# A change to a kernel

A Trainium2 kernel in raw Bass for eight cores. Each change is traced through the code before it is run; then its result is given, and at the end why.

## The inputs

From the reference program:

~~~python
D_MODEL = 1024
BATCH = 8
SEQ = 8192
DEPTH = 2
DEC_BATCH = 32
DEC_SEQ = 64
PAST_LEN = 4096
CHUNK = 64
MLP_CHUNK = 128
HEAD_DIM = 64
D_A = 512
N_HEADS_A = D_A // HEAD_DIM
D_B = 256
POOL_WINDOWS = (2, 4, 8, 16)
N_POOL_GROUPS = len(POOL_WINDOWS)
POOL_GROUP_DIM = D_B // N_POOL_GROUPS
POOL_STATE = max(POOL_WINDOWS) - 1
D_C = 256
N_HEADS_C = D_C // HEAD_DIM
CONV_W = 3
D_MIX = D_A + D_B + D_C
D_IN = 2 * D_A + D_B + 3 * D_C
D_FF = -(-8 * D_MODEL // (3 * 256)) * 256
ALPHA = (2 * DEPTH) ** 0.25
BETA = (8 * DEPTH) ** -0.25
LN_EPS = 1e-5
kernel_name = 'hybrid_stream_gmlp_pool_shortconv_step'
def setup_inputs(seed: int = 0) -> dict:
    key = jax.random.key(seed)
    ks = jax.random.split(key, 24)
    f32 = jnp.float32
    nrm = lambda k, shp, sc: jax.random.normal(k, shp, f32) * sc
    return {
        'x_prompt': nrm(ks[0], (BATCH, SEQ, D_MODEL), 1.0),
        'x_sample': nrm(ks[1], (DEC_BATCH, DEC_SEQ, D_MODEL), 1.0),
        'state_pool': nrm(ks[2], (DEPTH, DEC_BATCH, POOL_STATE, D_B), 1.0),
        'state_conv': nrm(ks[3], (DEPTH, DEC_BATCH, CONV_W - 1, D_C), 1.0),
        'ln_mix_g': 1.0 + nrm(ks[4], (DEPTH, D_MODEL), 0.02),
        'ln_mix_b': nrm(ks[5], (DEPTH, D_MODEL), 0.02),
        'w_in': nrm(ks[6], (DEPTH, D_MODEL, D_IN), D_MODEL ** -0.5),
        'v_norm_g': 1.0 + nrm(ks[7], (DEPTH, D_A), 0.02),
        'v_norm_b': nrm(ks[8], (DEPTH, D_A), 0.02),
        'w_spatial': nrm(ks[9], (DEPTH, N_HEADS_A, MLP_CHUNK, MLP_CHUNK), MLP_CHUNK ** -0.5),
        'b_spatial': 1.0 + nrm(ks[10], (DEPTH, N_HEADS_A, MLP_CHUNK), 0.02),
        'w_pool': nrm(ks[11], (DEPTH, N_POOL_GROUPS, POOL_GROUP_DIM, POOL_GROUP_DIM), POOL_GROUP_DIM ** -0.5),
        'pool_scale': 1.0 + nrm(ks[12], (DEPTH, D_B), 0.1),
        'conv_w': nrm(ks[13], (DEPTH, CONV_W, D_C), CONV_W ** -0.5),
        'w_out': nrm(ks[14], (DEPTH, D_MIX, D_MODEL), BETA * D_MIX ** -0.5),
        'ln_ffn_g': 1.0 + nrm(ks[15], (DEPTH, D_MODEL), 0.02),
        'ln_ffn_b': nrm(ks[16], (DEPTH, D_MODEL), 0.02),
        'w_gate': nrm(ks[17], (DEPTH, D_MODEL, D_FF), D_MODEL ** -0.5),
        'w_up': nrm(ks[18], (DEPTH, D_MODEL, D_FF), D_MODEL ** -0.5),
        'w_down': nrm(ks[19], (DEPTH, D_FF, D_MODEL), BETA * D_FF ** -0.5),
    }
~~~

## The kernel

This version passes the check below. Parts that the changes do not touch are left out, as marked.

~~~python
import collections
import contextlib
import numpy as np
import concourse.bass as bass
import concourse.mybir as mybir
from concourse.bass_utils import run_bass_kernel_spmd
F32 = mybir.dt.float32
BF16 = mybir.dt.bfloat16
F16 = mybir.dt.float16
AF = mybir.ActivationFunctionType
ALU = mybir.AluOpType
D = 1024
DFF = 2816
NK = 8
# ... lines 15 to 36 left out
class Sched:
# ... lines 38 to 44 left out
    def add(self, eng, fn, reads=(), writes=(), dma_chan=None):
        op = _Op(eng, fn, dma_chan is not None, dma_chan)
        op.idx = self.n
        self.n += 1
        deps = {}
        res = self.res
        def dep(o, raw):
            if (not o.is_dma) and (not op.is_dma) and o.eng == op.eng and op.eng == "pe":
                return
            deps[o.idx] = o
        for k in reads:
            st = res.get(k)
            if st is None:
                st = res[k] = [{}, {}]
            for o in st[0].values():
                dep(o, True)
        for k in writes:
            st = res.get(k)
            if st is None:
                st = res[k] = [{}, {}]
            for o in st[1].values():
                dep(o, False)
            for o in st[0].values():
                dep(o, False)
        tok = ("dma", dma_chan) if op.is_dma else eng
        for k in reads:
            res[k][1][tok] = op
        for k in writes:
            st = res[k]
            if st[1]:
                st[0] = {tok: op}
                st[1] = {}
            else:
                st[0][tok] = op
        op.deps = list(deps.values())
        if op.is_dma:
            c = self.chan_count.get(dma_chan, 0) + 1
            self.chan_count[dma_chan] = c
            op.sig = c
        self.ops[eng].append(op)
        return op
    def _plan_waits(self):
# ... lines 87 to 89 left out
        for op in allops:
            Ke = K[op.eng]
            need = {}
            for d in op.deps:
# ... lines 94 to 98 left out
                if cur is None or cur[0] < val:
# ... lines 100 to 125 left out
    def emit(self, final_wait_eng="sp"):
# ... lines 127 to 139 left out
        chans = sorted(self.chan_count.keys(), key=str)
        with contextlib.ExitStack() as st:
            esem = {e: st.enter_context(nc.semaphore("s_" + e)) for e in self.ENGS}
            csem = {}
            for i, c in enumerate(chans):
# ... lines 145 to 170 left out
class Bg:
# ... lines 172 to 175 left out
    def add(self, task):
        self.tasks.append(task)
    def _step(self):
        task = self.tasks[0]
        kind, cost, fn = task.steps.pop(0)
        if fn is not None:
# ... lines 182 to 209 left out
class Ring:
    def __init__(self, seq, slots, issue):
        self.seq, self.issue = seq, issue
        self.free = collections.deque(slots)
# ... lines 214 to 216 left out
    def fill(self):
# ... lines 218 to 222 left out
        if self.heir is not None and self.at == len(self.seq):
# ... lines 224 to 256 left out
class View:
    def __init__(self, group, which, after):
        self.group, self.which, self.after = group, which, after
# ... lines 260 to 262 left out
    def done(self):
        g = self.group
        low = min(g.at)
        if self.after is not None:
            self.after(g.ring.live[g.at[self.which] - low])
# ... lines 268 to 272 left out
        self.ring, self.at = ring, [0] * n
def shared_views(ring, n, after):
    g = Group(ring, n)
    return [View(g, i, after[i] if i < len(after) else None) for i in range(n)]
class Slot:
    def __init__(self, ap, keys, name, lasting):
        self.ap, self.keys, self.name, self.lasting = ap, keys, name, lasting
def build(npt):
    nc = bass.Bass("TRN2", target_bir_lowering=False)
    def din(name, shape):
        return nc.dram_tensor(name, shape, F32, kind="ExternalInput").ap()
    def dout(name, shape):
        return nc.dram_tensor(name, shape, F32, kind="ExternalOutput").ap()
    xp = din("xp", [npt, 128, NK, 512])
    xs = din("xs", [128, NK, 256])
    spool = din("spool", [2, 128, 2, 60])
    sconv = din("sconv", [2, 128, 2, 8])
    pvec = din("pvec", [128, 2 * P_LAYER])
    vrow = din("vrow", [2, 2, 512])
    wpk = din("wpk", [2, NUNIT, 128, 2048])
    wst = din("wst", [2, 128, 8, 128])
    bsp = din("bsp", [2, 2, 4, 128])
    wpl = din("wpl", [2, 64, 4, 64])
    cst = din("cst", [128, 34])
    yp = dout("yp", [npt, 128, NK, 512])
    ys = dout("ys", [128, NK, 256])
    o_pool_p = dout("o_pool_p", [2, 128, 2, 15])
    o_pool_s = dout("o_pool_s", [2, 128, 2, 60])
    o_conv_p = dout("o_conv_p", [2, 128, 2, 2])
# ... lines 302 to 308 stand in the diff
    xsreg = sb("xsreg", [128, 6144], BF16)
    big = sb("big", [128, 22528], BF16)
    xrA = sb("xrA", [128, NK, 512], F32)
    xrB = sb("xrB", [128, NK, 512], F32)
    xtA = sb("xtA", [128, NK, 512], BF16)
    xtB = sb("xtB", [128, NK, 512], BF16)
    vn = sb("vn", [128, 4, 512], BF16)
    xbuf = sb("xbuf", [128, 2, 528], F32)
    zscr = sb("zscr", [128, 2, 528], F32)
    zbuf = sb("zbuf", [128, 2, 516], F32)
    ybuf = sb("ybuf", [128, 2, 512], F32)
    cat = sb("cat", [128, NK, 512], BF16)
    sscr = sb("sscr", [128, 2, 512], F32)
    S1b = sb("S1", [128, 2, 512], F32)
    S2b = sb("S2", [128, 2, 512], F32)
    sq = sb("sq", [128, 2, 512], F32)
    shl = sb("shl", [128, 4, 512], BF16)
    mu = sb("mu", [128, 512], F32)
    rsd = sb("rsd", [128, 512], F32)
    wsT0 = sb("wsT0", [128, 16, 128], BF16)
    bmat0 = sb("bmat0", [128, 8, 128], F32)
    ones = sb("ones", [128, 128], BF16)
    cst_sb = sb("cst_sb", [128, 34], F32)
    pv = sb("pv", [128, 2 * P_LAYER], F32)
    av = sb("av", [128, 2 * P_LAYER], F32)
    a0 = sb("a0", [128, 2], F32)
    epst = sb("epst", [128, 1], F32)
    cbp = sb("cbp", [128, 3, 8], F32)
    cbh = sb("cbh", [128, 2, 4], BF16)
# ... lines 338 to 352 left out
    xrS = xsreg[:, 0:4096].bitcast(F32).rearrange("p (d t) -> p d t", d=NK)
    xtS = xsreg[:, 4096:6144].rearrange("p (d t) -> p d t", d=NK)
# ... lines 355 to 359 left out
    catB = big[:, O_CB:O_CB + 4096].rearrange("p (k t) -> p k t", k=NK)
# ... lines 361 to 371 left out
    S = Sched(nc)
    bg = Bg()
    st = {"pr": 0, "ln": None, "par": 0, "sc": 0, "tb": 0, "sg": 0, "s1": None, "late": None, "xs": None, "s3": None, "gu": None, "owner": [None, None]}
    held_banks = set()
    bank_age = list(range(8))
    def alloc1():
        b = next(b for b in bank_age if b not in held_banks)
        bank_age.remove(b)
        bank_age.append(b)
        return b
    def let_go(b):
        held_banks.discard(b)
        bank_age.remove(b)
        bank_age.append(b)
    def PS(b):
        return ("ps", b)
    class Tile:
        def __init__(self, kind, t, xr, xt, name):
            self.kind, self.t, self.xr, self.xt, self.name = kind, t, xr, xt, name
            self.T = 256 if kind == "s" else 512
            self.nch = self.T // 128
            self.xin = xs if kind == "s" else xp[t]
            self.yout = ys if kind == "s" else yp[t]
            self.task = None
            self.cat = catB if name == "B" and t == 1 else cat
        def CT(self, k):
            return G(O_CB + k * 512, O_CB + (k + 1) * 512) if self.cat is catB else [("cat", k)]
        def XR(self, d):
            return ("xr", self.name, d)
        def XT(self, k):
            return ("xt", self.name, k)
# ... lines 403 to 411 stand in the diff
    gcat = [cat[:, i:i + 2, :].rearrange("p a b -> p (a b)").bitcast(F32).rearrange("p (n c) -> p n c", n=2) for i in (4, 6)]
    gvn = [vn[:, i:i + 2, :].rearrange("p a b -> p (a b)").bitcast(F32).rearrange("p (n c) -> p n c", n=2) for i in (0, 2)]
    GCK = [[("cat", i), ("cat", i + 1)] for i in (4, 6)]
    GVK = [[("vn", i), ("vn", i + 1)] for i in (0, 2)]
    def pdma(fn, reads=(), writes=(), eng="sp"):
        st["pr"] += 1
        return S.add(eng, fn, reads=list(reads), writes=list(writes), dma_chan=("pr", st["pr"]))
    slots = [Slot(ring[:, i, :], [("ring", i)], i, True) for i in range(10)]
    start_slot = Slot(big[:, 15360:17408], G(15360, 17408), "e", False)
    late_slots = [Slot(xsreg[:, 0:2048], [SM.XR(d) for d in range(4)], 10, True),
                  Slot(xsreg[:, 2048:4096], [SM.XR(d) for d in range(4, 8)], 11, True),
                  Slot(xsreg[:, 4096:6144], [SM.XT(d) for d in range(8)], 12, True)]
    out_slots = [Slot(big[:, i * 2048:(i + 1) * 2048], G(i * 2048, (i + 1) * 2048), "o%d" % i, False) for i in range(4)]
    def cast_load(unit, slot):
        l, ui = unit
        S.add("pool", lambda e: e.dma_start(out=slot.ap, in_=wpk[l, ui]), writes=slot.keys, dma_chan=("cw", slot.name))
    def write_back(unit, slot):
        l, ui = unit
        S.add("sp", lambda e: e.dma_start(out=wbf[l, ui, :, 0:2048], in_=slot.ap), reads=slot.keys,
              writes=[("wbf", l, ui)], dma_chan=("wb", slot.name))
    def ring_load(unit, slot):
        kind, l, ui = unit
        if kind == "m":
            S.add("sp", lambda e: e.dma_start(out=slot.ap, in_=wbf[l, ui, :, 0:2048]), reads=[("wbf", l, ui)], writes=slot.keys,
                  dma_chan=("w", slot.name))
        elif kind == "g":
            pr, q = ui
            a, b = 2 * q, min(2 * q + 2, 7)
            S.add("sp", lambda e: e.dma_start(out=slot.ap[:, 0:(b - a) * 1024].rearrange("p (q c) -> p q c", c=1024), in_=wgu[l, pr, :, a:b, :]),
                  reads=[("wgu", l, pr, x, n) for x in range(a, b) for n in range(2)], writes=slot.keys, dma_chan=("w", slot.name))
        else:
            a, b = 16 * ui, min(16 * ui + 16, NDN)
            S.add("sp", lambda e: e.dma_start(out=slot.ap[:, 0:(b - a) * 128], in_=wdn[l, :, a * 128:b * 128]),
                  reads=[("wdn", l, q) for q in range(a, b)], writes=slot.keys, dma_chan=("w", slot.name))
# ... lines 446 to 448 left out
    def prep(unit, slot):
# ... lines 450 to 458 left out
        sub(H[2], Q[1], Q[0], tk, slot.keys)
        sub(H[0], Q[3], H[2], tk, slot.keys + tk)
        sub(H[1], Q[3], Q[1], tk, slot.keys)
        sub(H[3], Q[2], H[0], tk, slot.keys + tk)
        runs = []
        for i, (n, k) in enumerate(c4):
# ... lines 465 to 468 left out
        for r, (n, k0, i0, cnt) in enumerate(runs):
            c0 = (n % 2) * 1408 + k0 * 128
            for part, (p0, p1), src, rk in (("t", (1, 4), raw[:, 0:1536].rearrange("p (q c) -> p q c", q=3), tk),
                                            ("u", (5, 6), raw[:, 1536:2048].rearrange("p (q c) -> p q c", q=1), tk),
                                            ("b", (4, 7), slot.ap[:, 1024:2048].rearrange("p (q c) -> p q c", q=2), slot.keys),
                                            ("a", (0, 1), slot.ap[:, 0:512].rearrange("p (q c) -> p q c", q=1), slot.keys)):
# ... lines 475 to 482 left out
    def prep_pair(unit, slot):
        l, ui = unit
        pr, n = divmod(ui - U_GU - PAIR0, 2)
# ... lines 486 to 491 left out
        sub(H[2], Q[2], Q[0], slot.keys)
        sub(H[0], Q[3], H[2], slot.keys + tk)
        sub(H[1], Q[3], Q[2], slot.keys)
        sub(H[3], Q[1], H[0], slot.keys + tk)
        quads = slot.ap.rearrange("p (q c) -> p q c", q=4)
        rows = raw.rearrange("p (q c) -> p q c", q=4)
        for part, (p0, p1, step), src, rk in (("t", (1, 4, 1), rows[:, 0:3, :], tk), ("u", (5, 6, 1), rows[:, 3:4, :], tk),
                                              ("b", (4, 7, 2), quads[:, 1::2, :], slot.keys), ("a", (0, 1, 1), quads[:, 0:1, :], slot.keys)):
            ch = ("pt", buf, part, 0) if part in "tu" else ("pb", slot.name, part, 0)
            S.add("sp", lambda e, src=src, p0=p0, p1=p1, step=step: e.dma_start(
                out=wgu[l, pr, :, p0:p1:step, n * 512:(n + 1) * 512], in_=src), reads=rk,
                writes=[("wgu", l, pr, p, n) for p in range(p0, p1, step)], dma_chan=ch)
    def paired(ui):
        return U_GU + PAIR0 <= ui < U_GU + PAIR0 + GP
# ... lines 506 to 513 left out
    def load_xt(tl, ks=range(0, NK, 2)):
        for k in ks:
            S.add("pool", lambda e, k=k: e.dma_start(out=tl.xt[:, k:k + 2, :], in_=tl.xin[:, k:k + 2, :]),
                  writes=[tl.XT(k), tl.XT(k + 1)], dma_chan=("xt", tl.name, k))
    def load_xr(tl, after=()):
        for k in range(0, NK, 2):
            S.add("sp", lambda e, k=k: e.dma_start(out=tl.xr[:, k:k + 2, :], in_=tl.xin[:, k:k + 2, :]),
                  reads=list(after), writes=[tl.XR(k), tl.XR(k + 1)], dma_chan=("xr", tl.name, k))
# ... lines 522 to 536 left out
    sring = Ring(s_seq, slots + [start_slot], cast_load)
    order = steady_order(npt, GP)
    seq, plan = [], []
    def take(units):
        at = len(seq)
        seq.extend(units)
        return list(range(at, len(seq)))
    def dn_units(l, p):
        return [("d", l, j) for j in range(-(-22 * p // 16), -(-22 * (p + 1) // 16))]
    def pair_units(l, ps=range(GP // 2)):
        return [("g", l, (p, q)) for p in ps for q in range(4)]
    for o in order:
        l = o[2]
        if o[0] == "in":
            plan.append([take(("m", l, u) for u in range(U_V0, U_OUT))])
        elif o[0] == "out":
            plan.append([take(("m", l, u) for u in range(U_OUT, U_GU))])
        elif o[0] == "gu":
            plan.append([take(pair_units(l) if o[3] == 0 else [("m", l, U_GU + f) for f in GU_ORDER[o[3]:o[4]]])])
        else:
            pd, pg = [], []
            for p in range(14):
                pd += take(dn_units(l, p))
                if o[3] is not None:
                    pg += take(pair_units(o[3][1], [j for j, g in enumerate(DN_GAPS) if g == p]))
            plan.append([pd, pg])
    mring = Pool(seq, ring_load)
    def load_wst(l):
        S.add("pool", lambda e: e.dma_start(out=wsT0[:, 8 * l:8 * l + 8, :], in_=wst[l]), writes=[("wsT", l)], dma_chan=("ws", l, 0))
    def load_wst1(l):
        for gg in range(2):
# ... lines 568 to 598 stand in the diff
        pdma(lambda e, gg=gg: e.dma_start(out=ybuf[gg * 64:(gg + 1) * 64, 0, :].rearrange("p (a b) -> p a b", a=4)[:, :, gg * 64:(gg + 1) * 64],
                                          in_=wpl[gg]), reads=[("ybuf", 0)], writes=[("wpl", gg)])
    def load_state(l):
        S.add("sp", lambda e: e.dma_start(out=stin[:], in_=spool[l]), writes=["stin"], dma_chan="si1")
        S.add("sp", lambda e: e.dma_start(out=stin2[:], in_=sconv[l]), writes=["stin2"], dma_chan="si2")
        for i in range(2):
            S.add("sp", lambda e, i=i: e.dma_start(out=sscr[:, i, :], in_=vrow[l, i:i + 1, :].broadcast_to([128, 512])),
                  writes=[("sscr", i)], dma_chan=("svr", i))
    def load_bm(l):
        for hh in range(2):
            pr = slice(hh * 64, (hh + 1) * 64)
            pdma(lambda e, hh=hh, pr=pr: e.dma_start(
                out=bmat0[pr, 4 * l:4 * l + 4, :], in_=bsp[l, hh].unsqueeze(0).broadcast_to([64, 4, 128])), writes=[("bm0", l, hh)])
            for half in range(2):
                pdma(lambda e, hh=hh, pr=pr, half=half: e.dma_start(
# ... lines 614 to 624 stand in the diff
        S.add("dve", lambda e, li=li, sc=sc: e.tensor_scalar(out=wpT[:, li, :], in0=ybuf[:, 0, li * 128:(li + 1) * 128], scalar1=sc, scalar2=None,
                                                             op0=ALU.mult), reads=["pv", ("ybuf", 0), ("wpl", 0), ("wpl", 1)], writes=K_WP)
    def bias_sums():
        for i, c in enumerate((8, P_GF + 8, P_LAYER + 8)):
            av8 = av[:, c:c + 8]
            S.add("dve", lambda e, i=i, a=av8: e.tensor_tensor(out=cbp[:, i, 0:4], in0=a[:, 0:4], in1=a[:, 4:8], op=ALU.add), reads=["av"], writes=["cbp"])
        for w in (2, 1):
            S.add("dve", lambda e, w=w: e.tensor_tensor(out=cbp[:, :, 0:w], in0=cbp[:, :, 0:w], in1=cbp[:, :, w:2 * w], op=ALU.add), reads=["cbp"], writes=["cbp"])
        S.add("dve", lambda e: e.tensor_copy(out=cbh[:, 0, 0:3], in_=cbp[:, :, 0]), reads=["cbp"], writes=["cbh"])
        S.add("dve", lambda e: e.tensor_tensor(out=cbh[:, 1, 0:3], in0=cbp[:, :, 0], in1=cbh[:, 0, 0:3], op=ALU.subtract), reads=["cbp", "cbh"], writes=["cbh"])
    def bias_totals():
        b = alloc1()
        for q in range(2):
            S.add("pe", lambda e, q=q: e.matmul(ps[:, b, 0:3], lhsT=ones[:], rhs=cbh[:, q, 0:3], start=(q == 0), stop=(q == 1)),
                  reads=["ones", "cbh"], writes=[PS(b)])
        S.add("act", lambda e: e.activation(out=cb[:, 0:3], in_=ps[:, b, 0:3], func=AF.Copy, scale=1.0 / D), reads=[PS(b)], writes=["cb"])
    def bias_total(which, l):
        if which == "mix" and l == 0:
            return a0[:, 1:2], "a0"
        i = 2 * l if which == "ffn" else 1
        return cb[:, i:i + 1], "cb"
    def bm_of(l, var):
        return (bmat1 if var else bmat0), (K_BM1 if var else [("bm", l, 0)])
    def bm_loads(l, var):
        return [("bm1", l, hh, half) for hh in range(2) for half in range(2)] if var else [("bm0", l, hh) for hh in range(2)]
    def clear_ws(l):
        S.add("dve", lambda e: e.memset(wsT0[64:128, 8 * l:8 * l + 8, 0:64], 0.0), writes=WS(l, 0))
    def fold_v_bias(l, var):
# ... lines 653 to 671 left out
    def accx(tl, which, l, d, src, rk, lo=0, hi=None):
        ag, _, key = residual(which, l)
        xr = tl.xr[:, d, lo:tl.T if hi is None else hi]
        S.add("dve", lambda e: e.scalar_tensor_tensor(out=xr, in0=xr, scalar=ag(d), in1=src, op0=ALU.mult, op1=ALU.add),
              reads=rk + [tl.XR(d), key], writes=[tl.XR(d)])
    def flush(only=None):
        if st["late"] is not None and (only is None or st["late"] is only):
            st["late"]()
            st["late"] = None
    def stats(tl, which, l, d, first):
        T = tl.T
        _, ab, key = residual(which, l)
        xr = tl.xr[:, d, 0:T]
        par = st["par"]
        S1, S2, k1, k2 = S1b[:, par, 0:T], S2b[:, par, 0:T], ("S1", par), ("S2", par)
        if first:
            owner = st["owner"][par]
            if owner is not None:
# ... lines 690 to 693 left out
        S.add("act", lambda e: e.activation(out=o2, in_=xr, func=AF.Square, bias=ab(d)), reads=[tl.XR(d), key], writes=[ko])
        flush()
        if first:
            st["s1"] = (xr, tl.XR(d))
        else:
            other, ok = st["s1"] or (S1, k1)
            st["s1"] = None
            S.add("pool", lambda e: e.tensor_tensor(out=S1, in0=other, in1=xr, op=ALU.add), reads=[tl.XR(d), ok], writes=[k1])
# ... lines 702 to 705 left out
    def ln_task(tl, which, l):
        T = tl.T
# ... lines 708 to 715 left out
        def split(i):
            src, sk = (S1b[:, par, 0:T], ("S1", par)) if i == 0 else (S2b[:, par, 0:T], ("S2", par))
            def f():
                S.add("act", lambda e: e.copy(out=shl[:, 2 * i, 0:T], in_=src), reads=[sk], writes=[("shl", 2 * i)])
# ... lines 720 to 735 left out
        def norm(d):
            xr = tl.xr[:, d, 0:T]
            g = pv[:, g0 + d:g0 + d + 1]
            b_ = pv[:, g0 + 8 + d:g0 + 8 + d + 1]
            def f():
                S.add("dve", lambda e: e.scalar_tensor_tensor(out=xr, in0=xr, scalar=ab(d), in1=mu[:, 0:T], op0=ALU.add, op1=ALU.subtract),
                      reads=[tl.XR(d), key, "mu"], writes=[tl.XR(d)])
                S.add("dve", lambda e: e.tensor_tensor(out=xr, in0=xr, in1=rsd[:, 0:T], op=ALU.mult), reads=[tl.XR(d), "rsd"], writes=[tl.XR(d)])
                if final:
                    S.add("act", lambda e: e.activation(out=xr, in_=xr, func=AF.Identity, scale=g, bias=b_), reads=[tl.XR(d), "pv"], writes=[tl.XR(d)])
                    if d % 2:
                        S.add("sp", lambda e: e.dma_start(out=tl.yout[:, d - 1:d + 1, :], in_=tl.xr[:, d - 1:d + 1, 0:T]),
                              reads=[tl.XR(d - 1), tl.XR(d)], dma_chan=("xr", tl.name, d - 1))
                else:
                    S.add("act", lambda e: e.activation(out=tl.xt[:, d, 0:T], in_=xr, func=AF.Identity, scale=g, bias=b_),
                          reads=[tl.XR(d), "pv"], writes=[tl.XT(d)])
# ... lines 752 to 755 left out
        steps += [("d", 1.35, norm(d)) for d in range(NK)]
        if final and tl.kind == "p" and tl.t + 2 < npt:
            steps += [("t", 4.0 if tl.t else 9.0, None), ("d", 0.0, lambda: load_xr(P[tl.t + 2]))]
# ... lines 759 to 764 left out
    def stage_in(tl, l, W):
        sample = tl.kind == "s"
        T, nch = tl.T, tl.nch
# ... lines 768 to 781 left out
        def v_part(c, kc):
            u, b = u0 if kc < 4 else u1, vb[c]
            S.add("pe", lambda e: e.matmul(
                ps[:, b, :], lhsT=tl.xt[:, kc, c * 128:(c + 1) * 128], rhs=u.ap[:, (kc % 4) * 512:(kc % 4 + 1) * 512],
                start=(kc == 0), stop=(kc == 7)), reads=[tl.XT(kc)] + u.keys, writes=[PS(b)])
        for kc in range(6):
            for c in range(nch):
                v_part(c, kc)
            if kc % 2:
                yield 0.43 * nch, 0.0
        for c in range(nch):
# ... lines 793 to 797 left out
            yield 0.43, 0.9
        W.done()
        W.done()
        if tl is P[0] and l == 0:
# ... lines 802 to 825 left out
        if sample:
            for j in range(2):
                S.add("act", lambda e, j=j: e.copy(out=xbuf[:, j, 0:LP].rearrange("p (s q) -> p s q", s=4)[:, :, 0:15],
                                                   in_=stin[:, j, :].rearrange("p (s q) -> p s q", s=4)), reads=["stin"], writes=[("xbuf", j)])
                S.add("act", lambda e, j=j: e.copy(out=zbuf[:, j, 0:LC].rearrange("p (s q) -> p s q", s=4)[:, :, 0:2],
                                                   in_=stin2[:, j, :].rearrange("p (s q) -> p s q", s=4)), reads=["stin2"], writes=[("zbuf", j)])
        else:
            S.add("act", lambda e: e.copy(out=xbuf[:, :, 0:15], in_=ptail[:, l, :, :]), reads=["ptail%d" % l], writes=[("xbuf", 0), ("xbuf", 1)])
            S.add("act", lambda e: e.copy(out=zbuf[:, :, 0:2], in_=ctail[:, l, :, :]), reads=["ctail%d" % l], writes=[("zbuf", 0), ("zbuf", 1)])
        def fm_group(j):
            u = W.unit(0)
            b = alloc1()
            for kc in range(NK):
                S.add("pe", lambda e, kc=kc, b=b, w=u.ap: e.matmul(ps[:, b, 0:T], lhsT=w[:, kc * 256 + j * 128:kc * 256 + (j + 1) * 128],
                                                                   rhs=tl.xt[:, kc, 0:T], start=(kc == 0), stop=(kc == 7)),
                      reads=[tl.XT(kc)] + u.keys, writes=[PS(b)])
            return b
        dt = 1.73 * T / 512
        A, B = zscr[:, 0, :], zscr[:, 1, :]
        AK, BK = ("zscr", 0), ("zscr", 1)
        LO, HI, ALL = slice(0, 64), slice(64, 128), slice(0, 128)
        def pool_sums(j):
            X, XK = xbuf[:, j, :], ("xbuf", j)
            def add(o, ok, i, ik, at, sh, pr=ALL):
                S.add("pool", lambda e: e.tensor_tensor(out=o[pr, at:LP], in0=i[pr, at:LP], in1=i[pr, at - sh:LP - sh], op=ALU.add),
                      reads=[ik], writes=[ok])
            add(A, AK, X, XK, 1, 1)
            if j == 0:
                add(B, BK, A, AK, 3, 2, HI)
            else:
                add(B, BK, A, AK, 3, 2)
                add(A, AK, B, BK, 7, 4)
                add(B, BK, A, AK, 15, 8, HI)
        def pool_diff(j):
            X, XK = xbuf[:, j, :], ("xbuf", j)
            for pr, src, sk in ((LO, A, AK), (HI, B, BK)):
# ... lines 862 to 871 left out
        for j in range(2):
            b = fm_group(j)
            S.add("act", lambda e, j=j, b=b: e.copy(out=xb_valid(j), in_=seg(ps[:, b, 0:T])), reads=[PS(b)], writes=[("xbuf", j)])
            yield dt, 0.0
        pool_sums(0)
        W.done()
        if sample:
            for j in range(2):
                S.add("act", lambda e, j=j: e.copy(out=sto[:, j, :].rearrange("p (s q) -> p s q", s=4), in_=xb_valid(j)[:, :, 49:64]),
                      reads=[("xbuf", j)], writes=["sto"])
            S.add("sp", lambda e: e.dma_start(out=o_pool_s[l], in_=sto[:]), reads=["sto"], dma_chan="so1")
        else:
            S.add("act", lambda e: e.copy(out=ptail[:, l, :, :], in_=xbuf[:, :, T:T + 15]), reads=[("xbuf", 0), ("xbuf", 1)], writes=["ptail%d" % l])
            if tl.t == npt - 1:
                S.add("sp", lambda e: e.dma_start(out=o_pool_p[l], in_=ptail[:, l, :, :]), reads=["ptail%d" % l], dma_chan="so3")
        for j in range(2):
            b = fm_group(j)
            S.add("act", lambda e, j=j, b=b: e.copy(out=z_valid(j), in_=seg(ps[:, b, 0:T])), reads=[PS(b)], writes=[("zbuf", j)])
            yield dt, 0.0
# ... lines 891 to 897 left out
        for j in range(2):
# ... lines 899 to 910 left out
            yield dt, 2.2 if j == 0 else 2.5
        W.done()
        if sample:
            for j in range(2):
                S.add("act", lambda e, j=j: e.copy(out=sto2[:, j, :].rearrange("p (s q) -> p s q", s=4), in_=z_valid(j)[:, :, 62:64]),
                      reads=[("zbuf", j)], writes=["sto2"])
            S.add("sp", lambda e: e.dma_start(out=o_conv_s[l], in_=sto2[:]), reads=["sto2"], dma_chan="so2")
        else:
            S.add("act", lambda e: e.copy(out=ctail[:, l, :, :], in_=zbuf[:, :, T:T + 2]), reads=[("zbuf", 0), ("zbuf", 1)], writes=["ctail%d" % l])
            if tl.t == npt - 1:
                S.add("sp", lambda e: e.dma_start(out=o_conv_p[l], in_=ctail[:, l, :, :]), reads=["ctail%d" % l], dma_chan="so4")
        for j in range(2):
# ... lines 923 to 929 left out
            yield dt, 2.3
        W.done()
        if tl is P[0] and l == 0:
            fold_v_bias(0, 0)
        bm, bk = bm_of(l, var)
        for j in range(4):
# ... lines 936 to 953 left out
            yield 2.1 * T / 512, 1.4
    def after_acc(tl, which, l):
        tl.task = st["owner"][st["par"]] = ln_task(tl, which, l)
        bg.add(tl.task)
        st["par"] ^= 1
    def pool_fold(l, i):
        s = out_slots[i]
        b = alloc1()
        for dd in range(2):
            for kk in range(2):
                c0 = dd * 1024 + (4 + kk) * 128
                S.add("pe", lambda e, dd=dd, kk=kk, c0=c0, b=b: e.matmul(
                    ps[:, b, (2 * dd + kk) * 128:(2 * dd + kk + 1) * 128], lhsT=wpT[:, 2 * l + kk, :], rhs=s.ap[:, c0:c0 + 128], start=True, stop=True),
                    reads=K_WP + s.keys, writes=[PS(b)])
        S.add("act", lambda e: e.copy(out=s.ap.rearrange("p (a c) -> p a c", a=2)[:, :, 512:768], in_=ps[:, b, :].rearrange("p (a c) -> p a c", a=2)),
              reads=[PS(b)], writes=s.keys)
        write_back((l, U_OUT + i), s)
    def stage_out(tl, l, W, fold=False):
        T = tl.T
        KO = (6, 7, 4, 5, 0, 1, 2, 3)
        if fold:
            pool_fold(l, 0)
        for d in range(NK):
            if fold and d % 2 == 0 and d < 6:
                pool_fold(l, d // 2 + 1)
            u = W.unit(0)
            b = alloc1()
            for i, k in enumerate(KO):
                S.add("pe", lambda e, d=d, k=k, i=i, b=b, w=u.ap: e.matmul(
                    ps[:, b, 0:T], lhsT=w[:, (d % 2) * 1024 + k * 128:(d % 2) * 1024 + (k + 1) * 128],
                    rhs=tl.cat[:, k, 0:T], start=(i == 0), stop=(i == 7)), reads=tl.CT(k) + u.keys, writes=[PS(b)])
            if d % 2:
                W.done()
            acc(tl, "mix", l, d, b, d == 0)
            yield 1.73 * T / 512, 1.4 * T / 512
        after_acc(tl, "mix", l)
    def gu_block(tl, u, hv, hk):
        T = tl.T
        bb = []
        for wi in range(2):
            b = alloc1()
            bb.append(b)
            for kc in range(NK):
                S.add("pe", lambda e, kc=kc, b=b, wi=wi: e.matmul(ps[:, b, 0:T], lhsT=u.ap[:, wi * 1024 + kc * 128:wi * 1024 + (kc + 1) * 128],
                                                                  rhs=tl.xt[:, kc, 0:T], start=(kc == 0), stop=(kc == 7)),
                      reads=[tl.XT(kc)] + u.keys, writes=[PS(b)])
            if wi == 0:
# ... lines 1001 to 1003 left out
                yield 1.73 * T / 512, 0.0
        S.add("dve", lambda e: e.tensor_tensor(out=hv, in0=sscr[:, i, 0:T], in1=ps[:, bb[1], 0:T], op=ALU.mult),
              reads=[PS(bb[1]), ("sscr", i)], writes=hk)
    def x_sums(tl):
        lo, hi = slice(0, 256), slice(256, 512)
        A = lambda h, t: tl.xt[:, 4 * h:4 * h + 4, t]
        XKS = [tl.XT(k) for k in range(NK)]
        sm = lambda s: xsum[s // 2][:, s % 2]
        for o, a, b, op, rk in ((0, A(0, hi), A(1, hi), ALU.add, []), (1, sm(0), A(0, lo), ALU.subtract, XSK[0]),
                                (2, A(0, lo), A(0, hi), ALU.subtract, []), (3, A(1, lo), sm(1), ALU.subtract, XSK[0])):
            S.add("dve", lambda e, o=o, a=a, b=b, op=op: e.tensor_tensor(out=sm(o), in0=a, in1=b, op=op),
                  reads=XKS + rk, writes=XSK[o // 2])
    def gu_pair(tl, W, pr):
        lo, hi = slice(0, 256), slice(256, 512)
        f0 = PAIR0 + 2 * pr
        xv = lambda h, t: (lambda k: tl.xt[:, 4 * h + k, t], lambda k: [tl.XT(4 * h + k)])
# ... lines 1020 to 1027 left out
        prods = (("1", "A", xv(0, lo), False, True), ("6", "B", sv(1), True, True), ("7", "C", sv(2), True, True),
                 ("5", "D", sv(0), True, True), ("2", "A", xv(1, lo), False, False), ("4", "C", xv(1, hi), True, False),
                 ("3", "D", sv(3), False, False))
        for pos, (nm, bn, (rhs, rk), t16, fresh) in enumerate(prods):
# ... lines 1032 to 1038 left out
            for n in range(2):
                for k in range(4):
# ... lines 1041 to 1043 left out
                    S.add("pe", lambda e, n=n, w=w, r=rhs(k), b=b, go=(fresh and n == 0 and k == 0), end=(k == 3): e.matmul(
                        ps[:, b, n * 256:(n + 1) * 256], lhsT=w, rhs=r, start=go, stop=end, skip_group_check=True),
                        reads=rk(k) + u.keys, writes=[PS(b)])
            if pos % 2 or pos == 6:
                W.done()
            cost = 0.7
            if nm == "1":
                S.add("act", lambda e, b=b: e.copy(out=s0, in_=v2(b)), reads=[PS(b)], writes=K0)
                cost = 0.0
            elif nm == "6":
                tt(u2, s0, v2(b), K0 + [PS(b)], K2)
            elif nm == "7":
                tt(s0, u2, v2(b), K2 + [PS(b)], K0)
            elif nm == "5":
                tt(v0, s0, v2(b), K0 + [PS(b)], KV0)
            elif nm == "2":
                S.add("act", lambda e, b=b: e.activation(out=sscr[:, 0, :], in_=ps[:, b, :], func=AF.Silu), reads=[PS(b)], writes=[("sscr", 0)])
                cost = 0.0
            elif nm == "4":
                tt(v1, u2, v2(b), K2 + [PS(b)], KV1)
                S.add("act", lambda e: e.activation(out=s2[1], in_=v1, func=AF.Silu), reads=KV1, writes=[("sscr", 1)])
            else:
                tt(u2, u2, v2(b), K2 + [PS(b)], K2)
                tt(hid[:, f0:f0 + 2, lo], s2[0], u2, [("sscr", 0)] + K2, hk, ALU.mult)
                tt(hid[:, f0:f0 + 2, hi], s2[1], v0, [("sscr", 1)] + KV0, hk, ALU.mult)
                cost = 2.1
            yield 0.87, cost
    def half_sums(k0, k1):
        lo, hi = slice(0, 256), slice(256, 512)
        A = lambda h, t: hid[:, 11 * h + k0:11 * h + k1, t]
        HKS = HK(k0, k1) + HK(11 + k0, 11 + k1)
        sm = lambda s: ssum[:, s, k0:k1, :]
        for o, a, b, op in ((0, A(0, hi), A(1, hi), ALU.add), (1, sm(0), A(0, lo), ALU.subtract),
# ... lines 1077 to 1083 stand in the diff
            x_sums(tl)
# ... lines 1085 to 1091 stand in the diff
            yield y
            if n == 8:
                first_sums()
    def stage_gu(tl, l, W, f0, f1):
        if f0 == 0:
            ready(tl, l)
            for pr in range(GP // 2):
                yield from gu_pair(tl, W, pr)
            return
        late = st["xs"] != (tl.t, l)
        if late:
            bg.finish(tl.task)
        st["gu"] = (tl.t, l)
# ... lines 1105 to 1111 stand in the diff
            if i in SUMS_AT:
                half_sums(*SUMS_AT[i])
            yield 1.73, 2.5 if i in SUMS_AT else 0.7
        if f1 == NFC and l == 1 and tl.t + 2 < npt:
            load_xt(P[tl.t + 2])
    def stage_dn(tl, l, W):
        lo, hi = slice(0, 256), slice(256, 512)
        h16 = lambda s: (lambda k: ssum[:, s, k, :], lambda k: SK(s, k, k + 1))
        hb = lambda h, t: (lambda k: hid[:, 11 * h + k, t], lambda k: HK(11 * h + k, 11 * h + k + 1))
        tv = yflat.rearrange("p (n t c) -> p n t c", n=2, t=2)
        TK = [("ybuf", 0), ("ybuf", 1)]
        base = [0]
        heads = [alloc1(), alloc1()]
        held_banks.update(heads)
        v2 = lambda b: ps[:, b, :].rearrange("p (n c) -> p n c", n=2)
        s0, u2 = [cat[:, i:i + 2, :].rearrange("p a b -> p (a b)").bitcast(F32).rearrange("p (n c) -> p n c", n=2) for i in (0, 2)]
        SK0, SK1 = [("cat", 0), ("cat", 1)], [("cat", 2), ("cat", 3)]
        yy = zscr[:, 0, 0:512].rearrange("p (n c) -> p n c", n=2)
        def tt(out, a, b, r, w):
            S.add("dve", lambda e: e.tensor_tensor(out=out, in0=a, in1=b, op=ALU.add), reads=r, writes=w)
        def product(np_, pi, b, operand, t16, fresh):
            rhs, rk = operand
            for nn in range(2):
                for k in range(11):
                    q = dn_at(np_, pi, nn, k)
                    u = W.unit(q // 16 - base[0])
                    w = u.ap[:, (q % 16) * 128:(q % 16 + 1) * 128]
                    w = w.bitcast(F16) if t16 else w
                    S.add("pe", lambda e, nn=nn, w=w, r=rhs(k), go=(fresh and nn == 0 and k == 0), end=(k == 10): e.matmul(
                        ps[:, b, nn * 256:(nn + 1) * 256], lhsT=w, rhs=r, start=go, stop=end, skip_group_check=True),
                        reads=rk(k) + u.keys, writes=[PS(b)])
# ... lines 1143 to 1145 left out
        for np_ in range(2):
            product(np_, 0, heads[np_], hb(0, lo), False, True)
            yield 2.42, 1.0
        for np_ in range(2):
            bA = heads[np_]
            bank = {"A": bA}
            S.add("act", lambda e, o=s0, a=v2(bA): e.copy(out=o, in_=a), reads=[PS(bA)], writes=SK0)
            prods = (("6", "B", h16(1), True, True), ("7", "C", h16(2), True, True), ("5", "D", h16(0), True, True),
                     ("2", "A", hb(1, lo), False, False), ("4", "C", hb(1, hi), True, False), ("3", "D", h16(3), False, False))
            for pi, (nm, bn, operand, t16, fresh) in enumerate(prods):
# ... lines 1156 to 1187 left out
                yield 2.42, cost
# ... lines 1189 to 1192 left out
    def dn_plain(ti, l, gi, W):
        tl = TRIO[ti]
        T, ks = tl.T, DN_GROUPS[gi]
        m = len(ks)
        base = 0
        for n in range(4):
            for half in range(2):
                d = n + 4 * half
                b = alloc1()
                for i in range(m):
                    ci = n * m + i
                    u = W.unit(ci // 4 - base)
                    for kh in range(2):
                        c0 = (2 * kh + half) * 512 + (ci % 4) * 128
                        hv, hk = hid3(ti, 2 * i + kh)
                        S.add("pe", lambda e, b=b, w=u.ap[:, c0:c0 + 128], hv=hv, go=(i == 0 and kh == 0), end=(i == m - 1 and kh == 1): e.matmul(
                            ps[:, b, 0:T], lhsT=w, rhs=hv, start=go, stop=end), reads=hk + u.keys, writes=[PS(b)])
                if gi == 0:
                    accx(tl, "ffn", l, d, ps[:, b, 0:T], [PS(b)])
                else:
                    xr = tl.xr[:, d, 0:T]
                    S.add("dve", lambda e, xr=xr, b=b: e.tensor_tensor(out=xr, in0=xr, in1=ps[:, b, 0:T], op=ALU.add),
                          reads=[tl.XR(d), PS(b)], writes=[tl.XR(d)])
                    stats(tl, "ffn", l, d, d == 0)
                yield 0.43 * m * T / 512, (1.4 if gi else 0.75) * T / 512
            while 4 * (base + 1) <= (n + 1) * m:
                W.done()
                base += 1
        if gi:
            after_acc(tl, "ffn", l)
    class Outs:
        def __init__(self):
            self.at = 0
        def unit(self, i):
            return out_slots[self.at + i]
        def done(self):
            self.at += 1
    def startup(l):
        A, B, C = range(3)
        def gu(ti, i, first):
            if first:
                bg.finish(TRIO[ti].task)
            h = TRIO[ti].T / 512
            yield from gu_block(TRIO[ti], views[ti].unit(0), *hid3(ti, i))
            views[ti].done()
            yield 1.73 * h, 0.7 * h
        def mixer(ti):
            if l == 1:
                bg.finish(TRIO[ti].task)
# ... lines 1242 to 1255 stand in the diff
        for i in range(12 + 8):
            if i == 2:
                yield from stage_out(SM, l, Outs())
                if l == 0:
                    clear_ws(1)
                    bias_totals()
            for ti, lag in ((A, 0), (B, 6), (C, 8)):
                if 0 <= i - lag < 12:
                    yield from gu(ti, i - lag, i == lag)
        for ti in range(3):
            yield from dn_plain(ti, l, 0, views[ti])
            if l == 0 and ti < 2:
                fold_v_bias(1, ti)
        for i in range(10):
            yield from gu(A, i, False)
            if i >= 5:
                yield from gu(B, i - 5, False)
                yield from gu(C, i - 5, False)
        if l == 1 and npt > 2:
            load_xt(P[2])
        yield from dn_plain(A, l, 1, views[A])
        for i in range(5, 10):
            yield from gu(B, i, False)
            yield from gu(C, i, False)
        if l == 1 and npt > 3:
            load_xt(P[3])
        if l == 1:
            for at in range(2):
                yield from stage(at)
        yield from dn_plain(B, l, 1, views[B])
        yield from dn_plain(C, l, 1, views[C])
        if l == 0:
            for i in range(4):
                cast_load((1, U_OUT + i), out_slots[i])
    def stage(at):
        o, units = order[at], [Taker(mring, u) for u in plan[at]]
        stg, who, l = o[:3]
        tl = P[who]
        if stg == "in":
            if l == 1:
                bg.finish(tl.task)
            return with_sums(stage_in(tl, l, units[0]))
        if stg == "out":
            return stage_out(tl, l, units[0])
        if stg == "gu":
            return stage_gu(tl, l, units[0], *o[3:])
        return stage_mix(stage_dn(tl, l, units[0]), (P[o[3][0]], o[3][1]) if o[3] else None,
                         stage_gu(P[o[3][0]], o[3][1], units[1], 0, GP) if o[3] else None)
# ... lines 1304 to 1310 stand in the diff
                    yield next(gu)
    def run(g):
        for pe_us, dve_us in g:
            bg.advance(pe_us, dve_us)
    sring.heir = mring
    views = shared_views(sring, 3, (prep_unit, write_unit))
    run(startup(0))
    run(startup(1))
    for at in range(2, len(order)):
        run(stage(at))
    while bg.tasks:
        bg.finish(bg.tasks[0])
    with nc.allow_non_contiguous_dma(reason="small parameter and state transfers"):
        S.emit(final_wait_eng="sp")
    return nc
def steady_order(npt, gp):
    items = [[], []]
    for t in range(2, npt):
        for l in range(2):
            items[t % 2].append((t, l))
    out = []
    prev = None
    cover = gp + 8
    for x in (y for pair in zip(*items) for y in pair):
        out.append(("in",) + x)
        if prev:
            out.append(("gu",) + prev + (cover, cover + 1))
        out.append(("out",) + x)
        if prev:
# ... lines 1340 to 1360 left out
def _pack_weights(w_in, w_out, w_gate, w_up, w_down):
    out = np.empty((2, NUNIT, 128, 2048), np.float32)
    for l in range(2):
# ... lines 1364 to 1375 left out
        for u in range(11):
            for i, (n, k) in enumerate(combos[4 * u:4 * u + 4]):
# ... lines 1378 to 1427 left out
~~~

## The check

Each version is built for the chip and then run in the instruction-level simulator with its race detector on. The run must end, and the outputs must be finite and agree with the reference within bounds. A version can fail by a data race, a semaphore race, a deadlock, NaN or inf, wrong values, a read of memory that it has not written, or a refusal by the build. The simulator fills memory that was never written with NaN and refuses most reads of bytes that still belong to an earlier tile. The race detector takes semaphore waits and drains, with what follows from them, as order. Queue order serves between TensorE's matmuls and transposes, except in the row-tile case below; on another engine it does not order a compute instruction's write after an earlier compute instruction's read, whatever the distance. It also counts as data races, when nothing orders them, two engines on one PSUM bank and 32-partition quadrant, reads included; two matmuls from different row tiles of one tiling mode into one bank and quadrant; and two Pool instructions in which different Q7 cores both read or both write the same 16 partitions, the cores being counted from each operand's start partition. A wait on an engine's compute instruction covers its earlier compute instructions. Most reads of SBUF or PSUM bytes last written under another tensor's name are refused, padding included.

## Change 1, to the kernel above

~~~diff
--- before.py
+++ after.py
@@ -302,7 +302,7 @@
     o_conv_s = dout("o_conv_s", [2, 128, 2, 8])
     o_v = dout("o_v", [2, 256, 512])
     wbf = nc.dram_tensor("wbf", [2, U_DN, 128, WROW], BF16).ap()
-    wgu = nc.dram_tensor("wgu", [2, 4, 128, 7, 1024], BF16).ap()
+    wgu = nc.dram_tensor("wgu", [2, 5, 128, 7, 1024], BF16).ap()
     wdn = nc.dram_tensor("wdn", [2, 128, DNROW], BF16).ap()
     sb = nc.alloc_sbuf_tensor
     ring = sb("ring", [128, 10, 2048], BF16)
@@ -403,9 +403,9 @@
     P = [Tile("p", t, (xrA, xrB)[t % 2], (xtA, xtB)[t % 2], "AB"[t % 2]) for t in range(npt)]
     SM = Tile("s", 0, xrS, xtS, "S")
     TRIO = (P[0], P[1], SM)
-    DN_GAPS = (9, 9, 10, 11)
+    DN_GAPS = (10, 10, 10, 11, 11)
     GP = 2 * len(DN_GAPS)
-    PAIR0 = 3
+    PAIR0 = 1
     GU_ORDER = list(range(PAIR0, PAIR0 + GP)) + list(range(PAIR0)) + list(range(PAIR0 + GP, NFC))
     xsum = [b[:].rearrange("p a b -> p (a b)").bitcast(F16)[:, 0:2048].rearrange("p (s k t) -> p s k t", s=2, k=4) for b in (xbuf, zbuf)]
     XSK = [[("xbuf", 0), ("xbuf", 1)], [("zbuf", 0), ("zbuf", 1)]]
@@ -568,31 +568,27 @@
             S.add("pool", lambda e, gg=gg: e.dma_start(
                 out=wsT1[gg * 64:(gg + 1) * 64, 8 * l:8 * l + 8, gg * 64:(gg + 1) * 64], in_=wst[l, 0:64, :, 0:64]),
                 reads=K_WS1, writes=[("ws1", l, gg)], dma_chan=("ws", l, 1 + gg))
-    load_xt(P[0], (0,))
     sring_slots = sring.free
     first = [sring_slots.popleft() for _ in range(2)]
     sring_slots.extendleft(reversed(first))
     hold = collections.deque(list(sring_slots)[1:])
     sring.free = collections.deque([sring_slots[0]])
     sring.fill()
-    load_xt(P[0], (2, 4))
     sring.free = collections.deque([hold.popleft()])
     sring.fill()
-    load_xt(P[0], (6,))
     sring.free = collections.deque([hold.popleft() for _ in range(2)])
     sring.fill()
     load_wst(0)
     sring.free = collections.deque([hold.popleft() for _ in range(4)])
     sring.fill()
-    load_xt(P[1])
     for i in range(4):
         cast_load((0, U_OUT + i), out_slots[i])
     load_wst1(0)
-    load_xt(SM)
     sring.free = hold
     sring.fill()
     load_wst(1)
     load_wst1(1)
+    load_xr(P[0])
     pdma(lambda e: e.dma_start(out=pv[:], in_=pvec), writes=["pv"])
     pdma(lambda e: e.dma_start(out=cst_sb[:], in_=cst), writes=["cst"])
     for gg in range(2):
@@ -614,11 +610,20 @@
                     out=bmat1[pr, 4 * l:4 * l + 4, half * 64:(half + 1) * 64],
                     in_=bsp[l, hh][:, 0:64].unsqueeze(0).broadcast_to([64, 4, 64])), writes=[("bm1", l, hh, half)])
     load_bm(0)
-    load_xr(P[0], after=slots[6].keys)
+    load_xr(P[1], after=slots[4].keys)
     load_state(0)
-    load_xr(P[1], after=out_slots[3].keys)
-    load_xr(SM, after=out_slots[3].keys)
+    load_xr(SM, after=out_slots[1].keys)
     load_bm(1)
+    def make_xt(tl, k):
+        S.add("act", lambda e: e.copy(out=tl.xt[:, k:k + 2, :], in_=tl.xr[:, k:k + 2, 0:tl.T]),
+              reads=[tl.XR(k), tl.XR(k + 1)], writes=[tl.XT(k), tl.XT(k + 1)])
+    def making_xt(g, n0, tl):
+        for n, y in enumerate(g):
+            yield y
+            if n0 <= n < n0 + 4:
+                make_xt(tl, 2 * (n - n0))
+    for k in range(0, NK, 2):
+        make_xt(P[0], k)
     S.add("dve", lambda e: e.tensor_scalar(out=av[:], in0=pv[:], scalar1=ALPHA, scalar2=None, op0=ALU.mult), reads=["pv"], writes=["av"])
     for li in range(4):
         sc = pv[:, (li // 2) * P_LAYER + P_PS + li % 2:(li // 2) * P_LAYER + P_PS + li % 2 + 1]
@@ -1077,7 +1082,7 @@
                             (2, A(0, lo), A(0, hi), ALU.subtract), (3, A(1, lo), sm(1), ALU.subtract)):
             S.add("dve", lambda e, o=o, a=a, b=b, op=op: e.tensor_tensor(out=sm(o), in0=a, in1=b, op=op),
                   reads=HKS + (SK(o - 1, k0, k1) if o in (1, 3) and o != 3 else SK(1, k0, k1) if o == 3 else []), writes=SK(o, k0, k1))
-    SUMS_AT = {17: (3, 6), 19: (6, 9), 20: (9, 10), 21: (10, 11)}
+    SUMS_AT = {20: (7, 10), 21: (10, 11)}
     def ready(tl, l):
         if st["xs"] != (tl.t, l):
             bg.finish(tl.task)
@@ -1085,7 +1090,8 @@
             st["xs"] = (tl.t, l)
     def first_sums():
         if st["s3"] != st["gu"]:
-            half_sums(0, 3)
+            half_sums(0, 4)
+            half_sums(4, 7)
             st["s3"] = st["gu"]
     def with_sums(g):
         for n, y in enumerate(g):
@@ -1105,7 +1111,7 @@
         for n, i in enumerate(GU_ORDER[f0:f1]):
             if late and n == 5:
                 ready(tl, l)
-            if i == 17:
+            if i == 18:
                 first_sums()
             yield from gu_block(tl, W.unit(0), hid[:, i, :], HK(i, i + 1))
             W.done()
@@ -1242,14 +1248,14 @@
             yield from stage_in(TRIO[ti], l, views[ti])
         if l == 1:
             load_state(1)
-        yield from mixer(A)
+        yield from making_xt(mixer(A), 17, P[1]) if l == 0 else mixer(A)
         if l == 0:
             bias_sums()
         if l == 1:
             yield from stage_out(P[0], l, Outs(), fold=True)
         yield from mixer(B)
         if l == 0:
-            yield from stage_out(P[0], l, Outs(), fold=True)
+            yield from making_xt(stage_out(P[0], l, Outs(), fold=True), 3, SM)
             fold_v_bias(0, 1)
         yield from mixer(C)
         yield from stage_out(P[1], l, Outs())
@@ -1304,7 +1310,7 @@
     def stage_mix(dn, nxt, gu):
         for p, y in enumerate(dn):
             yield y
-            if nxt is not None and p == DN_GAPS[0] - 4:
+            if nxt is not None and p == DN_GAPS[0] - 2:
                 ready(*nxt)
             if nxt is not None:
                 for _ in range(7 * DN_GAPS.count(p)):
~~~

### Trace

1. Hunks in order.
   - `wgu` grows from 4 to 5 pairs (DRAM).
   - `DN_GAPS` gets 5 entries, so `GP` is 10, with `PAIR0` 1. `GU_ORDER` and all pair indices change.
   - Startup drops every `load_xt` of P[0], P[1] and SM, and moves `load_xr(P[0])` to the front.
   - `load_xr` of P[1] and SM gets other `after` keys. New `make_xt` and `making_xt` fill `xt` from `xr` on ACT.
   - `SUMS_AT` shrinks and `first_sums` covers k 0 to 7; its trigger in `stage_gu` moves from 17 to 18.
   - `startup(0)` wraps `mixer(A)` and `stage_out(P[0])` in `making_xt`.
   - `stage_mix` calls `ready` at p = 8 instead of 5.

2. `wgu` bounds. `pr, n = divmod(ui - U_GU - PAIR0, 2)` with `paired` true for offsets 1 to 10 gives pr 0 to 4 and n 0 or 1. `wgu[l, pr, ...]` has first extents 2 and 5. `ring_load` of kind "g" takes pr from `pair_units`, `range(GP // 2)`, which is also 0 to 4. In bounds, and every pair that is read has writers for n = 0 and 1.

3. `GU_ORDER` is now 1..10, 0, 11..21, which is 10 + 1 + 11 = 22 entries, each once. Plain units start at index GP = 10, so chunk 0 is the first of them. `write_back` serves units that are not paired; the choice between the two is on left-out lines.

4. Do pairs overwrite `hid` chunks that `stage_dn` still reads? The dn yields number 2 + 2*6 = 14, p = 0..13. The half h = 0 is read only by `hb(0, lo)` at p 0 and 1; the later operands are `h16`, `hb(1, lo)` and `hb(1, hi)`, so `ssum` and chunks 11..21. The first pair starts after p = 10 and the pairs write chunks 1..10. No live chunk is touched, and the `HK` keys order the accesses.

5. Pair count in `stage_mix`: `7 * DN_GAPS.count(p)` is 21 at p = 10 and 14 at p = 11, together 35. `gu_pair` yields 7 times, 5 pairs, so 35. The plan places pairs 0, 1, 2 after p = 10 and 3, 4 after p = 11, matching the order of consumption. `ready` at p = 8 still precedes the first pair at p = 10, so `x_sums` are issued before use.

6. Are the sums taken after their chunks? `cover = gp + 8` is 18, and `GU_ORDER[0:18]` is 1..10, 0, 11..17. `half_sums(0, 4)` and `(4, 7)` read 0..6 and 11..17: all done. `if i == 18: first_sums()` catches the other path at that point. `{20: (7, 10), 21: (10, 11)}` reads 18..20 after chunk 20 and 21 after chunk 21. The ranges 0-4, 4-7, 7-10, 10-11 tile 0..11. The later part of `steady_order` is left out; `gp` is what it is given, and `cover` comes from it.

7. `make_xt` as an instruction: ACT copy from `tl.xr` F32 in SBUF to `tl.xt` BF16 in SBUF. For P[0] the slices are 2 by 512; for SM T is 256 and `xrS` has 256 columns. It reads `XR(k)`, `XR(k+1)`, whose writer is the `load_xr` DMA, and writes the matching `XT` keys. Legal operands, and `Sched.add` records the dependency. The values are the raw input, provided `xr` is not yet rescaled. For P[1], `accx` first changes `xr` in its own `stage_out`, after mixers B and C; SM is likewise later. P[0] is copied before any stage runs. No stale or scaled value.

8. Who now writes `xt` before the first read? For P[0], `for k in range(0, NK, 2): make_xt(P[0], k)` gives k = 0, 2, 4, 6: all eight chunks. For SM, `making_xt(stage_out(P[0], ...), 3, SM)`: `stage_out` yields once per d, n = 0..7. The condition `n0 <= n < n0 + 4` holds at n = 3, 4, 5, 6, so k = 0, 2, 4, 6. All eight chunks are issued before `mixer(C)`.

9. For P[1], `making_xt(mixer(A), 17, P[1])` needs n = 17, 18, 19, 20, so at least 21 yields from `mixer(A)`. At l = 0, `mixer` only does `yield from stage_in`. Question: does `stage_in` on P[0] yield 21 times? T is 512 and nch is 4.
   - `for kc in range(6)` with `if kc % 2`: kc 1, 3, 5, so 3 yields, n = 0..2.
   - `for c in range(nch)`: 4 yields, n = 3..6.
   - first `fm_group` loop (into `xbuf`): 2, n = 7, 8.
   - second loop (into `zbuf`): 2, n = 9, 10.
   - `yield dt, 2.2 if j == 0 else 2.5`: 2, n = 11, 12.
   - `yield dt, 2.3`: 2, n = 13, 14.
   - `for j in range(4)` with `yield 2.1 * T / 512, 1.4`: 4, n = 15..18.

   The total is 19, with last n = 18.

10. Could left-out lines hold two more yields? Those spans cannot be read here. The printed costs can be set against the work: 3 yields of 0.43*4 and 4 of 0.43 account for all eight kc of v over four chunks. The eight `dt` yields account for eight 128-column groups, the 256 + 768 columns of the pool and conv inputs. The four of 2.1 hold the 512 u columns plus the spatial product. `D_IN` = 2*512 + 256 + 768 = 2048 is used up, so no matmul work is left for a further yield. The printed lines show 19.

11. Following 19 through: n = 17 gives `make_xt(P[1], 0)`. On resuming after n = 18, `make_xt(P[1], 2)` is issued, then the generator ends. The calls with k = 4 and k = 6 never happen. `xtB` chunks 0..3 are written, 4..7 are not. The removed `load_xt(P[1])` was the other startup writer; `load_xt(P[3])` comes only in `startup(1)`, and the layer norm writes `XT` after `stage_out(P[1])`.

12. The reader is `mixer(B)`, next for this tile: `v_part(c, 4)` takes `lhsT=tl.xt[:, 4, c*128:(c+1)*128]`. `Sched` finds no writer under `("xt", "B", 4)`, adds no dependency and raises nothing, so the matmul goes ahead over never-written bytes of `xtB`. The simulator holds NaN there.

13. Remaining place: `load_xr(P[1], after=slots[4].keys)` only adds a wait on an already issued `cast_load`, and `out_slots[1]` is loaded before `load_xr(SM)`. No cycle appears from these.

14. Weighing: pair indices, sums, gaps and the new copies close. The yield count does not; it is certain on every schedule because it is decided while the instructions are issued. The forecast is that TensorE reads half of `xtB` unwritten in the first layer of P[1]; NaN further on would be its consequence. The remaining doubt is a yield on an unseen line of `stage_in`.

Verdict before the run: it reads memory that it has not written, or goes out of bounds (chance of passing: 30 in 100).

### Result

The version read memory that it had not written, or went out of bounds.

~~~text
RuntimeError: Attempt to read data for sbuf tensor xtB (id: 12) accessed memory that's uninitialized
~~~

## Trying a fix

Steps 9 to 12 found it: the message's `xtB` is the `xt` of P[1]. With 17, only n = 17 and 18 of 19 yields fire, leaving chunks 4 to 7 unwritten. Starting at 15 fits all four copies; SM's 3 already fits its eight yields.

~~~diff
--- before.py
+++ after.py
@@ -1249,5 +1249,5 @@
         if l == 1:
             load_state(1)
-        yield from making_xt(mixer(A), 17, P[1]) if l == 0 else mixer(A)
+        yield from making_xt(mixer(A), 15, P[1]) if l == 0 else mixer(A)
         if l == 0:
             bias_sums()
~~~

At n = 15, 16, 17 and 18 the wrapper issues k = 0, 2, 4 and 6, the last on resumption before the generator ends, so all eight chunks have a writer before `mixer(B)`. The copies still wait for the `load_xr` DMAs through their keys, and `xrB` is not yet rescaled. No space is added. The remaining risk is a second fault behind this one, in the new pair layout or on left-out preparation lines. Chance of passing: 82 in 100.

The patched version passed the check.

The pass confirms that starting at 15 gives every chunk of `xtB` a writer before its reader; the patched version was not run on a chip. The patch cures the fault and keeps the whole change. The copies for P[1] are issued two yields earlier, and by the printed count no yield is left to spare. A flush of the missing copies at the end of `making_xt` would also serve. The 19 rests partly on spans left out of `stage_in`.

## Why change 1 failed

The rule comes from the check: most reads of memory that was never written are refused, this matmul's among them. `Sched` does not object, because a read key without a writer adds no dependency. In the passing kernel `load_xt(P[1])` wrote all eight chunks, whatever the number of yields. On a chip (not run) the code would feed whatever bytes stood there into half of P[1]'s input, so the result would be harmed.

The trace in hindsight. The forecast was right, by the right cause. Steps 9 and 11 decided it, and both hold. Step 10 rested on left-out spans of `stage_in`. The results settle its doubt as far as it matters: the failure means fewer than 21 yields, and the pass with 15 means at least 19. Step 13 leaned on the unprinted body of `Ring.fill` for which loads are already issued; the pass of the patched version, which keeps those lines, shows no deadlock there.

To carry over. When a change replaces a load by copies issued at chosen yields of another generator, count that generator's yields for that tile and layer and check that the last trigger index exists before the first reader is issued.
